# A change to a kernel

A Trainium2 kernel in Tile. Each change is traced through the code before it is run; then its result is given, and at the end why.

## The inputs

From the reference program:

~~~python
D_MODEL = 1024
BATCH = 1
SEQ = 2048
DEPTH = 1
CHUNK = 64
MIX_WIDTH = D_MODEL
RET_WIDTH = MIX_WIDTH // 2
RWKV_WIDTH = MIX_WIDTH - RET_WIDTH
RET_HEADS = 4
RET_HEAD_DIM = RET_WIDTH // RET_HEADS
RWKV_HEAD_DIM = 64
RWKV_HEADS = RWKV_WIDTH // RWKV_HEAD_DIM
DECAY_LORA = 64
AAA_LORA = 64
GATE_LORA = 128
RWKV_COLS = 3 * RWKV_WIDTH + DECAY_LORA + AAA_LORA + GATE_LORA
IN_COLS = 4 * RET_WIDTH + RWKV_COLS
N_GROUPS = 4
EXPERTS_PER_GROUP = 8
N_EXPERTS = N_GROUPS * EXPERTS_PER_GROUP
TOP_K = 2
D_EXPERT = 512
MOE_BLOCK = 128
ROPE_BASE = 10000.0
NORM_EPS = 1e-6
RET_GN_EPS = 1e-5
RWKV_GN_EPS = 64e-5
kernel_name = 'hymba_retnet_rwkv7_hiermoe_block'
_drawn_inputs = setup_inputs
def setup_inputs(seed: int = 0) -> dict:
    key = jax.random.key(seed)
    ks = jax.random.split(key, 24)
    L, D = DEPTH, D_MODEL
    nrm = lambda k, shape, s: jax.random.normal(k, shape, jnp.float32) * s
    return {
        'x': nrm(ks[0], (BATCH, SEQ, D), 1.0),
        'norm1_gain': 1.0 + nrm(ks[1], (L, D), 0.02),
        'w_in': nrm(ks[2], (L, D, IN_COLS), D ** -0.5),
        'ret_gn_gain': 1.0 + nrm(ks[3], (L, RET_WIDTH), 0.02),
        'rwkv_mu': jax.random.uniform(ks[4], (L, RWKV_COLS), jnp.float32),
        'rwkv_w0': nrm(ks[5], (L, RWKV_WIDTH), 0.5) + 0.5,
        'rwkv_w_up': nrm(ks[6], (L, DECAY_LORA, RWKV_WIDTH), 0.5 * DECAY_LORA ** -0.5),
        'rwkv_a0': nrm(ks[7], (L, RWKV_WIDTH), 0.5),
        'rwkv_a_up': nrm(ks[8], (L, AAA_LORA, RWKV_WIDTH), 0.5 * AAA_LORA ** -0.5),
        'rwkv_g_up': nrm(ks[9], (L, GATE_LORA, RWKV_WIDTH), GATE_LORA ** -0.5),
        'rwkv_k_k': 0.85 + nrm(ks[10], (L, RWKV_WIDTH), 0.05),
        'rwkv_k_a': 1.0 + nrm(ks[11], (L, RWKV_WIDTH), 0.05),
        'rwkv_r_k': nrm(ks[12], (L, RWKV_HEADS, RWKV_HEAD_DIM), 0.1),
        'rwkv_gn_gain': 1.0 + nrm(ks[13], (L, RWKV_WIDTH), 0.02),
        'w_out': nrm(ks[14], (L, MIX_WIDTH, D), MIX_WIDTH ** -0.5),
        'norm2_gain': 1.0 + nrm(ks[15], (L, D), 0.02),
        'w_route_group': nrm(ks[16], (L, D, N_GROUPS), D ** -0.5),
        'b_route_group': nrm(ks[17], (L, N_GROUPS), 0.01),
        'w_route_expert': nrm(ks[18], (L, D, N_EXPERTS), D ** -0.5),
        'b_route_expert': nrm(ks[19], (L, N_EXPERTS), 0.01),
        'w_gate': nrm(ks[20], (L, N_EXPERTS, D, D_EXPERT), D ** -0.5),
        'w_up': nrm(ks[21], (L, N_EXPERTS, D, D_EXPERT), D ** -0.5),
        'w_down': nrm(ks[22], (L, N_EXPERTS, D_EXPERT, D), D_EXPERT ** -0.5),
        'final_norm_gain': 1.0 + nrm(ks[23], (D,), 0.02),
    }
def setup_inputs(seed=0):
    import zlib
    import numpy as np
    out = dict(_drawn_inputs(seed))
    spreads = {}
    factors = {'ret_gn_gain': 13.111,
     'rwkv_k_k': 24.046,
     'rwkv_gn_gain': 14.589,
     'b_route_group': 24.42,
     'b_route_expert': 14.198,
     'final_norm_gain': 8.472,
     'norm2_gain': 4.261}
    for name, (base, spread) in spreads.items():
        noise = np.random.default_rng([zlib.crc32(name.encode()), seed]).standard_normal(out[name].shape)
        drawn = base * np.exp(spread * noise) if base else spread * noise
        out[name] = __import__('jax').numpy.asarray(drawn.astype(out[name].dtype))
    for name, factor in factors.items():
        out[name] = (out[name] * factor).astype(out[name].dtype)
    return out
~~~

## The kernel

This version passes the check below. Parts that the changes do not touch are left out, as marked.

~~~python
import math
from contextlib import ExitStack
import numpy as np
import concourse.bass as bass
import concourse.tile as tile
from concourse import mybir
F32 = mybir.dt.float32
F32R = mybir.dt.float32r
BF16 = mybir.dt.bfloat16
I32 = mybir.dt.int32
AF = mybir.ActivationFunctionType
ALU = mybir.AluOpType
AX = mybir.AxisListType
PSUM = bass.MemoryType.PSUM
DRAM = bass.MemoryType.DRAM
S = 2048
TS = 2176
D = 1024
G = 512
NG = S // G
SG = 256
C0 = math.exp(-0.5)
PRI, PRW, PRF, PRC, PRO = 9000, 6000, 6000, 7000, 0
PB = (2,) * 7 + (1, 1)
HL2 = 2
HLD = {2: 4}
FB = (3, 3, 3, 3, 2, 1, 1)
NRAW, NSP = 7, ((2, 1, 1), (2, 1, 1), (2, 1, 1))
SPLITS = ("av ap av vp", "av ap av av", "av ap av vp")
PRP, PRQ, PRN, PRA, PRM, PRT = 3000, 9000, 8, 6, 0, 0
RSC = 128.0 ** -0.5
PC = {"mu": (0, 14), "w0": (14, 4), "a0": (18, 4), "k_k": (22, 4), "k_a": (26, 4), "r_k": (30, 4),
      "gn": (34, 4), "rgn": (38, 4)}
CC = {}
def _const_blob():
    p = np.arange(128)
    parts = []
    def add(name, a):
        a = np.asarray(a, np.float32).reshape(128, -1)
        off = sum(x.shape[1] for x in parts)
        CC[name] = (off, a.shape[1])
        parts.append(a)
    same = (p[:, None] // 64 == p[None, :] // 64).astype(np.float32)
# ... lines 44 to 46 left out
    s, t = p[:, None] % 64, p[None, :] % 64
    add("maskp", np.where(p[None, :] < 64, s < t, s <= t))
    g = 1.0 - np.exp2(-5.0 - np.arange(4, dtype=np.float64))
    lg = np.log(g)
# ... lines 51 to 63 left out
def _xident():
    xi = np.zeros((4, 32, 8, 32), np.float32)
    for q in range(4):
        for r in range(8):
            xi[q, :, r, 4 * r + q] = 1.0
    return xi.reshape(128, 8, 32)
# ... lines 70 to 72 left out
    def add(name, a):
        a = np.asarray(a, np.float32)
        off[name] = (sum(x.shape[1] for x in parts), a.shape[1])
        parts.append(a)
# ... lines 77 to 80 left out
    row = lambda a: np.broadcast_to(np.asarray(a, np.float32)[None], (128, len(a)))
# ... lines 82 to 86 left out
def _rope_tables():
    half = 64
    inv = np.float32(10000.0) ** (-(np.arange(half, dtype=np.float32)) / np.float32(half))
    inv = (10000.0 ** (-np.arange(half, dtype=np.float64) / half)).astype(np.float32)
    ang = (np.arange(S, dtype=np.float32)[None, :] * inv[:, None]).astype(np.float32)
    c, s = np.cos(ang.astype(np.float64)), np.sin(ang.astype(np.float64))
    return (np.concatenate([c, c], 0).astype(np.float32), np.concatenate([s, -s], 0).astype(np.float32))
def build(tc, A, out, dbg=None, phases=3):
    nc = tc.nc
    V, SC, GP, PE, SY = nc.vector, nc.scalar, nc.gpsimd, nc.tensor, nc.sync
    es = ExitStack()
    dram = es.enter_context(tc.tile_pool(name="dram", bufs=1, space=DRAM))
    pf_d = dram.tile([14, 128, S], F32, name="pf_d")
    mx_d = dram.tile([8, 128, S], F32, name="mx_d")
    h_d = dram.tile([S, D], F32, name="h_d")
    xt_d = dram.tile([S, D], F32, name="xt_d")
    yb_d = dram.tile([2 * S, D], F32, name="yb_d")
    tab_d = dram.tile([32 * TS, 1], F32, name="tab_d")
    nl_d = dram.tile([16, 32, 32, 32], F32, name="nl_d")
    xl_d = dram.tile([16, 32, 32, 32], F32, name="xl_d")
    def mk(lab):
        if dbg is not None:
            dbg.setdefault("marks", []).append((lab, int(nc.get_next_instruction_name()[2:])))
    def mm(o, l, r, start=True, stop=True):
        PE.matmul(o, l, r, start=start, stop=stop)
    def rsqrt(pool, v, n, tag):
        y = pool.tile([128, n], F32, name=f"rs_y{n}", tag=f"rsy{n}")
        t = pool.tile([128, n], F32, name=f"rs_t{n}", tag=f"rst{n}")
        hx = pool.tile([128, n], F32, name=f"rs_h{n}", tag=f"rsh{n}")
        V.tensor_scalar(y.bitcast(I32), v.bitcast(I32), 1, None, op0=ALU.arith_shift_right)
        V.tensor_scalar(y.bitcast(I32), y.bitcast(I32), -1.0, float(0x5F3759DF), op0=ALU.mult, op1=ALU.add)
        V.tensor_scalar(hx, v, -0.5, None, op0=ALU.mult)
        for _ in range(3):
            V.tensor_tensor(t, y, y, op=ALU.mult)
            V.tensor_tensor(t, t, hx, op=ALU.mult)
            V.scalar_tensor_tensor(y, t, 1.5, y, op0=ALU.add, op1=ALU.mult)
        return y
    def split_w(hl, raw):
        SC.copy(hl[:, 0], raw)
        V.tensor_tensor(hl[:, 1], raw, hl[:, 0].bitcast(F32), op=ALU.subtract)
    def split_ps(ps, dst_h, dst_l):
        SC.copy(dst_h, ps)
        V.tensor_tensor(dst_l, ps, dst_h.bitcast(F32), op=ALU.subtract)
    rw, ga = ExitStack(), ExitStack()
    def opener(stack, side):
        return lambda n, b, **kw: stack.enter_context(tc.tile_pool(name=n, bufs=b, side=side, reuse_waits="tile", **kw))
    lp, gp = opener(rw, "left"), opener(ga, "right")
    tr, rp, sm, cp = lp("tr", 8), lp("rp", 1), lp("sm", 2), lp("cp", 1)
    pb, pr, py, pz = lp("pb", 2, space=PSUM), lp("pr", 1, space=PSUM), lp("py", 1, space=PSUM), lp("pz", 1, space=PSUM)
    gc, xp, ntp = gp("gc", 1), gp("xp", 4), gp("ntp", 1)
    wh, wr, ev, rk, rc = gp("wh", 3), gp("wr", 4), gp("ev", 3), gp("rk", 2), gp("rc", 4)
    pj, pkb = gp("pj", 2, space=PSUM), gp("pk", 1, space=PSUM)
    if True:
        cst = cp.tile([128, CST.shape[1]], F32, name="cst")
        SY.dma_start(cst, A["cst"])
        csg = gc.tile([128, CSG.shape[1]], F32, name="csg")
        SY.dma_start(csg, A["csg"])
        def cc(n, t=cst):
            o, w = CC[n]
            return t[:, o:o + w]
        ident, blk2, sel2, maskp = cc("ident"), cc("blk2"), cc("sel2"), cc("maskp")
        scanm, dmask, qdec, kdec = cc("scanm"), cc("dmask", csg), cc("qdec", csg), cc("kdec", csg)
        pcol = cp.tile([128, 42], F32, name="pcol")
        SY.dma_start(pcol, A["pcol"])
        def pcl(n, i):
            o, _ = PC[n]
            return pcol[:, o + i:o + i + 1]
        def pcr(n):
            o, w = PC[n]
            return pcol[:, o:o + w]
        pd = cp.tile([128, 14 + 4 * 4], F32, name="pd")
# ... lines 158 to 163 left out
        hrg = cp.tile([128, 4], F32, name="hrg")
        V.tensor_scalar(hrg, pcr("rgn"), 0.5, None, op0=ALU.mult)
        hrk = cp.tile([128, 4], F32, name="hrk")
        V.tensor_scalar(hrk, pcr("r_k"), 0.5, None, op0=ALU.mult)
        lw = cp.tile([128, 2, 512], F32, name="lw")
# ... lines 169 to 171 left out
        g1c = cp.tile([128, 8], F32, name="g1c")
        SY.dma_start(g1c, A["g1c"])
        prevc = cp.tile([128, 14], F32, name="prevc")
        V.memset(prevc, 0.0)
        epsn = cp.tile([128, 1], F32, name="epsn")
        V.memset(epsn, 1e-6)
        sbd = cp.tile([128, 4, 128], F32, name="sbd")
        V.memset(sbd, 0.0)
        srt = gc.tile([128, 4, 128], F32, name="srt")
        V.memset(srt, 0.0)
        inv_ = [cp.tile([128, 4, 2, 128], F32, name=f"inv{i}") for i in range(2)]
        for b_ in inv_:
            GP.memset(b_, 0.0)
        mbd = cp.tile([128, 4, 128], F32, name="mbd")
        GP.memset(mbd, 0.0)
        wbd = cp.tile([128, 4, 128], F32, name="wbd")
        GP.memset(wbd, 0.0)
        def soon():
            return tc.high_priority(offset=PRI)
        def wchunk(src):
            raw = wr.tile([128, 512], F32, name="wraw")
            SY.dma_start(raw, src)
            hl = wh.tile([128, 2, 512], F32R, name="whl")
            with soon():
                SC.copy(hl[:, 0], raw)
                V.tensor_tensor(hl[:, 1], raw, hl[:, 0].bitcast(F32), op=ALU.subtract)
            return hl
        def gemm_fm(i, nT):
            ps = pj.tile([128, 512], F32, name="pj")
            for kh in range(2):
                hl = wchunk(A["win"][i, :, kh * 512:(kh + 1) * 512])
                for k in range(4):
                    wa, wb = (hl[:, z, k * 128:(k + 1) * 128] for z in range(2))
                    n = nT[kh * 4 + k]
                    mm(ps, wa, n[:, 0], kh + k == 0, False)
                    mm(ps, wa, n[:, 1], False, False)
                    mm(ps, wb, n[:, 0], False, kh == 1 and k == 3)
            return ps
        def gemm_v(i, nT):
            ps = [pj.tile([128, 2, 256], F32, name="pj") for _ in range(2)]
            for kh in range(4):
                hl = wchunk(A["wv"][i, kh // 2, :, (kh % 2) * 512:(kh % 2 + 1) * 512])
                for q in range(2):
                    for z in range(2):
                        sl = slice((q * 2 + z) * 128, (q * 2 + z + 1) * 128)
                        for k in range(2):
                            wa, wb = (hl[:, y, k * 256:(k + 1) * 256] for y in range(2))
                            n = nT[kh * 2 + k]
                            mm(ps[q][:, z], n[:, 0, sl], wa, z + k + kh == 0, False)
                            mm(ps[q][:, z], n[:, 1, sl], wa, False, False)
                            mm(ps[q][:, z], n[:, 0, sl], wb, False, z == 1 and k == 1 and kh == 3)
            return ps
        XN = {}
        def norm_a(g):
            xs = []
            ss = sm.tile([128, 4], F32, name="ss1")
            for tt in range(4):
                r0 = g * G + tt * 128
                xt = xp.tile([128, D], F32, name="xt")
                SY.dma_start(xt, A["x"][r0:r0 + 128, :])
                sq = ev.tile([128, 512], F32, name="ev").bitcast(BF16)
# ... lines 233 to 239 left out
        def norm_b(g):
            xs, nT = XN.pop(g), []
            for k in range(8):
                ps = pj.tile([128, 512], F32, name="pj")
                for tt in range(4):
                    PE.transpose(ps[:, tt * 128:(tt + 1) * 128], xs[tt][:, k * 128:(k + 1) * 128], ident)
                n = ntp.tile([128, 2, 512], F32R, name=f"nT{k}")
# ... lines 247 to 252 left out
        def rwkv_proj(g, nT):
            for ti in (12, 13, 4, 5, 6, 7, 0, 1, 2, 3, 8, 9, 10, 11):
                ps = gemm_fm(12 + ti, nT)
                fo = ev.tile([128, 512], F32, name="ev")
# ... lines 257 to 264 left out
                elif ti == 13:
                    SC.activation(fo, fo, AF.Tanh, scale=0.5)
                    GP.tensor_scalar(fo, fo, 0.5, 0.5, op0=ALU.mult, op1=ALU.add)
                SY.dma_start(pf_d[ti, :, g * G:(g + 1) * G], fo)
        def head_center(y, nh, hd, eps, sq):
            y3 = y.rearrange("p (h d) -> p h d", h=nh)
            s1 = sm.tile([128, nh], F32, name=f"hs{nh}", tag=f"hs{nh}")
            V.tensor_reduce(s1, y3, axis=AX.X, op=ALU.add)
            V.tensor_scalar(s1, s1, -1.0 / hd, None, op0=ALU.mult)
            GP.tensor_tensor(y3, y3, s1[:, :, None].to_broadcast([128, nh, hd]), op=ALU.add)
            SC.activation(sq, y, AF.Square)
            v1 = sm.tile([128, nh], F32, name=f"hv{nh}", tag=f"hv{nh}")
            V.tensor_reduce(v1, sq.rearrange("p (h d) -> p h d", h=nh), axis=AX.X, op=ALU.add)
            V.tensor_scalar(v1, v1, 1.0 / hd, eps, op0=ALU.mult, op1=ALU.add)
            rs = rsqrt(sm, v1, nh, "hn")
            GP.tensor_tensor(y3, y3, rs[:, :, None].to_broadcast([128, nh, hd]), op=ALU.mult)
        ST, FN = {}, {}
        def rwkv_prep(u):
            t0 = u * 128
            mk(f'prep{u}')
            ar = rp.tile([128, 4, 2, 128], F32, name="ar", bufs=2)
            pt = rp.tile([128, 4, 2, 2, 128], F32, name="pt", bufs=2)
            bkt = rp.tile([128, 2, 512], F32, name="bkt", bufs=2)
            uv = rp.tile([128, 2, 512], F32, name="uv", bufs=2)
            bon = rp.tile([128, 4, 128], F32, name="bon", bufs=3)
            wc = rp.tile([128, 4, 2], F32, name="wc", bufs=2)
            def tmp(tag="tr", **kw):
                return tr.tile([128, 512], F32, name=tag, tag=tag, **kw)
            f3 = lambda x: x.rearrange("p (f t) -> p f t", f=4)
            c8 = lambda x: x.rearrange("p (c t) -> p c t", t=64)
            lo = tr.tile([128, 128], F32, name="lo", bufs=1)
            lg = tr.tile([128, 128], F32, name="lg", bufs=3)
            kt, rt, vt = tmp(), tmp(), tmp()
            SY.dma_start(lo, pf_d[12, :, t0:t0 + 128])
            SY.dma_start(lg, pf_d[13, :, t0:t0 + 128])
            for dst, b in ((kt, 4), (rt, 0), (vt, 8)):
                SY.dma_start(f3(dst), pf_d[b:b + 4, :, t0:t0 + 128].rearrange("f p t -> p f t"))
            psw = pb.tile([128, 4, 128], F32, name="pb")
            for i in range(4):
                mm(psw[:, i], lw[0:64, 0, i * 128:(i + 1) * 128], lo[0:64], i == 0, i == 3)
            psa = pb.tile([128, 4, 128], F32, name="pb")
# ... lines 306 to 308 left out
            for i in range(4):
                SC.activation(f3(sg_)[:, i], psw[:, i], AF.Tanh, bias=hw0[:, i:i + 1], scale=0.5)
                SC.activation(f3(ta)[:, i], psa[:, i], AF.Tanh, bias=ha0[:, i:i + 1], scale=0.5)
                SC.activation(f3(kkr)[:, i], f3(kt)[:, i], AF.Copy, scale=pcl("k_k", i))
                SC.activation(f3(kk2)[:, i], f3(kt)[:, i], AF.Square, scale=pcl("k_k", i))
            GP.tensor_scalar(sg_, sg_, 0.5, 0.5, op0=ALU.mult, op1=ALU.add)
            iw, wt = tmp(), sg_
            for i in range(4):
                V.tensor_tensor_scan(f3(iw)[:, i], scanm, f3(sg_)[:, i], 0.0, op0=ALU.mult, op1=ALU.add)
            SC.activation(wt, iw, AF.Exp, scale=-C0)
            SC.activation(iw, iw, AF.Exp, scale=C0)
            pss = pb.tile([128, 8], F32, name="pb")
            for i in range(4):
                mm(pss, f3(kk2)[:, i], sel2[:, i * 8:(i + 1) * 8], i == 0, i == 3)
            inv8 = sm.tile([128, 8], F32, name="inv8")
            V.tensor_scalar(inv8, pss, 2e-24, None, op0=ALU.max)
            V.reciprocal(inv8, inv8)
            SC.copy(kk2.rearrange("p (h x) -> p h x", x=64), inv8[:, :, None].to_broadcast([128, 8, 64]))
            psi = pb.tile([128, 4, 128], F32, name="pb")
            for i in range(4):
                PE.transpose(psi[:, i], f3(kk2)[:, i], ident)
            inv = kk2
            arv = ar.rearrange("p f c x -> p (f c) x")
            V.scalar_tensor_tensor(arv[:, :, 1:64], c8(kkr)[:, :, 1:64], -1.0, c8(wt)[:, :, 0:63], op0=ALU.mult, op1=ALU.mult)
            V.tensor_scalar(arv[:, :, 0:1], c8(kkr)[:, :, 0:1], -1.0, None, op0=ALU.mult)
            V.tensor_tensor(arv[:, :, 64:128], c8(rt), c8(wt), op=ALU.mult)
            V.tensor_copy(wc.rearrange("p f c -> p (f c)")[:, :, None], c8(wt)[:, :, 63:64])
            bk = tr.tile([128, 8, 128], F32, name="bk", bufs=1)
            V.tensor_tensor(inv, psi.rearrange("p f t -> p (f t)"), kkr, op=ALU.mult)
            V.scalar_tensor_tensor(inv, ta, 1.0, inv, op0=ALU.add, op1=ALU.mult)
            V.tensor_tensor(bk[:, :, 0:64], c8(inv), c8(iw), op=ALU.mult)
            for i in range(4):
                SC.activation(f3(ta)[:, i], f3(ta)[:, i], AF.Identity, bias=oka[:, i:i + 1], scale=hka[:, i:i + 1])
            GP.tensor_tensor(kt, kt, ta, op=ALU.mult)
            V.tensor_tensor(bk[:, :, 64:128], c8(kt), c8(iw), op=ALU.mult)
            for i in range(4):
                V.scalar_tensor_tensor(f3(rt)[:, i], f3(rt)[:, i], hrk[:, i:i + 1], f3(kt)[:, i], op0=ALU.mult, op1=ALU.mult)
            psb = pb.tile([128, 4, 128], F32, name="pb")
            mm(psb.rearrange("p f t -> p (f t)"), blk2, rt)
            V.tensor_tensor(bon, psb, f3(vt), op=ALU.mult)
            psv = pb.tile([128, 512], F32, name="pb")
            for i in range(4):
                PE.transpose(psv[:, i * 128:(i + 1) * 128], f3(vt)[:, i], ident)
            SC.copy(uv[64:128, 0], psv[0:64])
            SC.copy(uv[64:128, 1], psv[64:128])
            for i in range(0, 4, 2):
                for h in range(2):
                    hs = slice(h * 64, h * 64 + 64)
                    psp = pb.tile([128, 4, 128], F32, name="pb")
                    for q in range(4):
                        mm(psp[:, q], bk[hs, i * 2 + q], ar[hs, i + q // 2, q % 2], q == 0, q == 3)
                    V.tensor_tensor(pt[:, i:i + 2, :, h], psp.rearrange("p (f c) x -> p f c x", f=2),
                                    maskp[:, None, None, :].to_broadcast([128, 2, 2, 128]), op=ALU.mult)
                pst = pb.tile([128, 2, 2, 128], F32, name="pb")
                for q in range(4):
                    PE.transpose(pst[:, q % 2, q // 2], bk[:, i * 2 + q], ident)
                SC.copy(bkt[:, :, i * 128:(i + 2) * 128], pst.rearrange("p c f x -> p c (f x)"))
            mk(f'solve{u}')
            for b in range(2):
                SY.dma_start(nl_d[u, b * 16:(b + 1) * 16].rearrange("l s t -> s l t"),
                             pt[b * 32:(b + 1) * 32, :, :, :, b * 32:(b + 1) * 32].rearrange("s f c h t -> s (f c h) t"))
            ln = rp.tile([128, 32, 32], F32, name="ln")
            xl = rp.tile([128, 8, 32], F32, name="xl")
            tm = rp.tile([128, 80], F32, name="tm")
            for q in range(4):
                SY.dma_start(ln[q * 32:(q + 1) * 32], nl_d[u])
            SY.dma_start(xl, A["xident"])
            for t in range(31):
                n, r = 31 - t, t // 4 + 1
                tv = tm[:, 0:r * n].rearrange("p (s n) -> p s n", n=n)
                GP.tensor_tensor(tv, xl[:, 0:r, t:t + 1].to_broadcast([128, r, n]),
                                ln[:, t:t + 1, t + 1:32].to_broadcast([128, r, n]), op=ALU.mult)
                GP.tensor_tensor(xl[:, 0:r, t + 1:32], xl[:, 0:r, t + 1:32], tv, op=ALU.add)
            for q in range(4):
                SY.dma_start(xl_d[u].rearrange("l (r q) t -> q l r t", q=4)[q], xl[q * 32:(q + 1) * 32])
            ST[u] = (ar, pt, bkt, uv, bon, wc, lg)
        def rwkv_inv(u):
            mk(f'inv{u}')
            pt, tt = ST[u][1], inv_[u % 2]
            for i in range(4):
                GP.tensor_copy(mbd[i * 32:(i + 1) * 32, :, i * 32:(i + 1) * 32], pt[0:32, :, i // 2, i % 2, 32:64])
            t1s = rp.tile([128, 4, 32], F32, name="t1s")
            t2s = rp.tile([128, 4, 32], F32, name="t2s")
            for f in range(4):
# ... lines 393 to 399 left out
            ps = py.tile([128, 3, 4, 32], F32, name="psi")
            PE.transpose(ps[:, 0].rearrange("p f x -> p (f x)"), t1s.rearrange("p f x -> p (f x)"), ident)
            V.tensor_copy(t1s, ps[:, 0])
            for f in range(4):
                mm(ps[:, 1, f], mbd[:, f], t1s[:, f], f == 0, f == 3)
            for i in range(4):
                sl = slice(i * 32, (i + 1) * 32)
                (V.tensor_copy if i % 2 else SC.copy)(wbd[sl, :, sl], ps[sl, 1])
            for f in range(4):
                mm(ps[:, 2, f], wbd[:, f], t2s[:, f], f == 0, f == 3)
            for i in range(4):
                c, o = i // 2, (i % 2) * 64
                (V.tensor_copy if i % 2 else SC.copy)(tt[o:o + 32, :, c, o + 32:o + 64], ps[i * 32:(i + 1) * 32, 2])
        def rwkv_chain(u):
            ar, pt, bkt, uv, bon, wc, lg = ST.pop(u)
            tt = inv_[u % 2]
            mk(f'chain{u}')
            for c in range(2):
                psr = pr.tile([128, 8, 64], F32, name="psr")
                for h in range(8):
                    mm(psr[:, h], pt[64:128, h // 2, c, h % 2], uv[64:128, c, h * 64:(h + 1) * 64], h == 0, False)
                for f in range(4):
                    mm(psr[:, 2 * f:2 * f + 2], ar[:, f, c], sbd[:, f], False, f == 3)
                rs_ = rp.tile([128, 4, 64], F32, name="rs_")
                pr4 = psr.rearrange("p (f h) v -> p f h v", h=2)
                V.tensor_copy(rs_[0:64], pr4[0:64, :, 0])
                SC.copy(rs_[64:128], pr4[0:64, :, 1])
                if c == 0:
                    yt = tr.tile([128, 512], F32, name="yt", bufs=2)
                SC.copy(yt[c * 64:c * 64 + 64], psr[64:128].rearrange("p h v -> p (h v)"))
                psu = pz.tile([128, 4, 64], F32, name="psz")
                for f in range(4):
                    mm(psu[:, f], tt[:, f, c], rs_[:, f], f == 0, f == 3)
                u4 = uv[0:64, c].rearrange("p (f h v) -> p f h v", h=2, v=64)
                V.tensor_copy(u4[:, :, 0], psu[0:64])
                SC.copy(u4[:, :, 1], psu[64:128])
                pss_ = pz.tile([128, 4, 128], F32, name="psz")
                for f in range(4):
                    mm(pss_[:, f], bkt[:, c, f * 128:(f + 1) * 128], uv[:, c, f * 128:(f + 1) * 128], f == 0, f == 3)
                for q in range(2):
                    ps_, cs = slice(q * 64, q * 64 + 64), slice(q * 64, q * 64 + 64)
                    V.tensor_tensor(sbd[ps_, :, cs], sbd[ps_, :, cs], pss_[ps_, :, cs], op=ALU.add)
                    V.tensor_tensor(sbd[ps_, :, cs], sbd[ps_, :, cs], wc[ps_, :, c:c + 1].to_broadcast([64, 4, 64]), op=ALU.mult)
                psy = pz.tile([128, 8, 64], F32, name="psz")[0:64]
                for h in range(8):
                    mm(psy[:, h], pt[0:64, h // 2, c, h % 2, 64:128], uv[0:64, c, h * 64:(h + 1) * 64], h == 0, h == 7)
                dst = yt[c * 64:c * 64 + 64]
                V.tensor_tensor(dst, dst, psy.rearrange("p h v -> p (h v)"), op=ALU.add)
            FN[u] = (yt, bon, lg)
        def rwkv_fin(u):
            t0 = u * 128
            yt, bon, lg = FN.pop(u)
            f3 = lambda x: x.rearrange("p (f t) -> p f t", f=4)
            mk(f'fin{u}')
            head_center(yt, 8, 64, 64e-5, py.tile([128, 512], F32, name="psi"))
            psn = py.tile([128, 4, 128], F32, name="psi")
            for f in range(4):
                PE.transpose(psn[:, f], yt[:, f * 128:(f + 1) * 128], ident)
            mo = f3(yt)
            for f in range(4):
                V.scalar_tensor_tensor(mo[:, f], psn[:, f], pcl("gn", f), bon[:, f], op0=ALU.mult, op1=ALU.add)
            psg = py.tile([128, 4, 128], F32, name="psi")
            for f in range(4):
                mm(psg[:, f], lw[:, 1, f * 128:(f + 1) * 128], lg, f == 0, f == 3)
            V.tensor_tensor(mo, mo, psg, op=ALU.mult)
            SY.dma_start(mx_d[4:8, :, t0:t0 + 128].rearrange("f p t -> p f t"), mo)
        VT = {}
        def ret_head(g, h, nT, cs_t, sn_t):
            def rope(ps, nm):
                t1 = rk.tile([128, 512], F32, name=nm)
                t_2 = ev.tile([128, 512], F32, name="ev")
                with soon():
                    V.tensor_tensor(t1, ps, cs_t, op=ALU.mult)
                    V.tensor_tensor(t_2[0:64], ps[64:128], sn_t[64:128], op=ALU.mult)
                    V.tensor_tensor(t_2[64:128], ps[0:64], sn_t[0:64], op=ALU.mult)
                GP.tensor_tensor(t1, t1, t_2, op=ALU.add)
                return t1
            kT = rope(gemm_fm(4 + h, nT), "kT")
            qT = rope(gemm_fm(h, nT), "qT")
            gs = rk.tile([128, 512], F32, name="gs")
# ... lines 480 to 483 left out
            if h % 2 == 0:
                vtm = gc.tile([128, 4, 256], F32, name="vtm")
                ps = gemm_v(h // 2, nT)
                with soon():
                    for q in range(2):
                        SC.copy(vtm[:, 2 * q:2 * q + 2], ps[q])
                VT[0] = vtm
            mk(f'core{g}')
# ... lines 492 to 494 left out
        def core(g, h, kT, qT, gs, vtm):
            pk = pj if (g, h) == (NG - 1, 3) else pkb
            pkn = "pj" if pk is pj else "pk"
            vs = slice((h % 2) * 128, (h % 2 + 1) * 128)
            pst = pk.tile([128, 4, 128], F32, name=pkn)
            for b in range(4):
                PE.transpose(pst[:, b], kT[:, b * 128:(b + 1) * 128], ident)
            ktm = rc.tile([128, 4, 128], F32, name="rc")
            SC.activation(ktm, pst, AF.Copy, scale=kdec[:, h:h + 1])
            pss = pk.tile([128, 4, 128], F32, name=pkn)
            for b in range(4):
                bs = slice(b * 128, (b + 1) * 128)
                mm(pss[:, b], kT[:, bs], qT[:, bs], b == 0, b == 3)
            sT = rc.tile([128, 4, 128], F32, name="rc")
            V.tensor_tensor(sT, pss, dmask[:, None, h * 128:(h + 1) * 128].to_broadcast([128, 4, 128]), op=ALU.mult)
            psk = pk.tile([128, 4, 128], F32, name=pkn)
            for b in range(4):
                mm(psk[:, b], ktm[:, b], vtm[:, b, vs], b == 0, b == 3)
            sb = rc.tile([128, 4, 128], F32, name="rc")
            V.tensor_copy(sb[:, 0], srt[:, h])
            for b in range(4):
                dst = sb[:, b + 1] if b < 3 else srt[:, h]
                V.scalar_tensor_tensor(dst, sb[:, b], G128[h], psk[:, b], op0=ALU.mult, op1=ALU.add)
            psy = pk.tile([128, 512], F32, name=pkn)
            for b in range(4):
                bs = slice(b * 128, (b + 1) * 128)
                mm(psy[:, bs], qT[:, bs], sb[:, b], b == 0, b == 3)
            y = rc.tile([128, 512], F32, name="rc")
            SC.activation(y, psy, AF.Copy, scale=qdec[:, h:h + 1])
            psy = pk.tile([128, 512], F32, name=pkn)
            for b in range(4):
                mm(psy[:, b * 128:(b + 1) * 128], sT[:, b], vtm[:, b, vs], b == 0, b == 3)
            V.tensor_tensor(y, y, psy, op=ALU.add)
            head_center(y, 4, 128, 1e-5, pk.tile([128, 512], F32, name=pkn))
            psn = pk.tile([128, 512], F32, name=pkn)
            for b in range(4):
                PE.transpose(psn[:, b * 128:(b + 1) * 128], y[:, b * 128:(b + 1) * 128], ident)
            mo = rc.tile([128, 512], F32, name="rc")
# ... lines 533 to 535 left out
        for g in range(NG):
# ... lines 537 to 561 left out
            cs_t = gc.tile([128, 512], F32, name="cs_t")
            sn_t = gc.tile([128, 512], F32, name="sn_t")
# ... lines 564 to 574 left out
    if True:
        ct = k2.tile([128, CST2.shape[1]], F32, name="ct")
# ... lines 577 to 580 left out
        g2b = k2.tile([128, D], F32, name="g2b")
        SY.dma_start(g2b, A["g2"].broadcast_to([128, D]))
        wrt = k2.tile([128, 8, 36], F32, name="wrt")
        SY.dma_start(wrt, A["wr"])
        brt = k2.tile([128, 36], F32, name="brt")
        SY.dma_start(brt, A["br"].broadcast_to([128, 36]))
        wgt = k2.tile([128, 16, 2], F32, name="wgt")
        base = k2.tile([128, 32], F32, name="base")
        V.tensor_copy(base, eoff)
        g2c = k2.tile([128, 8], F32, name="g2c")
        SY.dma_start(g2c, A["g2c"])
        V.tensor_tensor(wrt, wrt, g2c[:, :, None].to_broadcast([128, 8, 36]), op=ALU.mult)
        fill = hxp.tile([128, TS // 16], F32, name="w4")
        GP.memset(fill, 8192.0)
        for i in range(4):
            SY.dma_start(tab_d.rearrange("(i p t) o -> i p (t o)", i=4, p=128)[i], fill)
        wo = [(wop7 if k == 7 else wop).tile([128, 2, 1024], F32R, name=f"wo{k}") for k in range(8)]
        for k in range(7, -1, -1):
            for hf in range(2):
                raw = mrp.tile([128, 512], F32, name="mraw")
                hs = slice(hf * 512, (hf + 1) * 512)
                SY.dma_start(raw, A["wout"][k][:, hs])
                split_w(wo[k][:, :, hs], raw)
        def w4(t):
            return rwp.tile([128, D], F32, name="raw") if t >= PRN else hxp.tile([128, D], F32, name="w4")
        def tile2(t):
            r0 = t * 128
            mT = []
            for z in range(1, -1, -1):
                raw = mrp.tile([128, 512], F32, name="mraw").rearrange("p (k t) -> p k t", k=4)
                SY.dma_start(raw, mx_d[z * 4:z * 4 + 4, :, r0:r0 + 128].rearrange("k p t -> p k t"))
                m = mtp.tile([128, 2, 4, 128], F32R, name="mT")
# ... lines 613 to 616 left out
            ps = [accr.tile([128, 512], F32, name="acc") for _ in range(2)]
            for k in range(7, -1, -1):
                ma, mb = (mT[k // 4][:, z, k % 4] for z in range(2))
                for n in range(2):
                    ns = slice(n * 512, (n + 1) * 512)
                    mm(ps[n], ma, wo[k][:, 0, ns], k == 7, False)
                    mm(ps[n], mb, wo[k][:, 0, ns], False, False)
                    mm(ps[n], ma, wo[k][:, 1, ns], False, k == 0)
            for n in range(2):
                ns = slice(n * 512, (n + 1) * 512)
                with soon():
                    V.tensor_tensor(hx[:, ns], ps[n], hx[:, ns], op=ALU.add)
            return hx
        def post(tiles):
            t0, n = tiles[0][0], len(tiles)
            ss = s2.tile([128, 2, 2], F32, name="ss")[:, 0:n]
            psl = tpp.tile([128, n, 36], F32, name="tp")
            for q, (t, hx) in enumerate(tiles):
                xT = []
                for hf in range(2):
                    ps = accl.tile([128, 4, 128], F32, name="acc") if t >= PRA else tpp.tile([128, 4, 128], F32, name="tp")
                    for k in range(4):
                        PE.transpose(ps[:, k], hx[:, (hf * 4 + k) * 128:(hf * 4 + k + 1) * 128], ident)
                    xT.append(xhp.tile([128, 4, 128], F32, name="xh"))
                    SC.copy(xT[hf], ps)
                for hf in range(2):
                    sq = xhp.tile([128, 512], BF16, name="sq", bufs=1)
# ... lines 644 to 647 left out
            def sm_(nm, *shape, dt=F32, **kw):
                return s2.tile([128, 2, *shape], dt, name=nm, **kw)[:, 0:n]
            def over(x, m):
                return x[:, :, None].to_broadcast([128, n, m])
            def row(x, m):
                return x[:, None, :].to_broadcast([128, n, m])
            v = sm_("sv")
            V.tensor_tensor(v, ss[:, :, 0], ss[:, :, 1], op=ALU.add)
# ... lines 656 to 660 left out
            def first(val, m_, iot, nm):
                m = sm_(nm + "m")
                V.tensor_reduce(m, val, axis=AX.X, op=ALU.max)
                eq = sm_(nm + "e", m_)
                V.tensor_tensor(eq, val, over(m, m_), op=ALU.is_equal)
                V.scalar_tensor_tensor(eq, eq, -64.0, row(iot, m_), op0=ALU.mult, op1=ALU.add)
                i = sm_(nm + "i")
                V.tensor_reduce(i, eq, axis=AX.X, op=ALU.min)
                V.tensor_tensor(eq, eq, over(i, m_), op=ALU.is_equal)
                return m, eq
# ... lines 671 to 676 left out
            V.tensor_reduce(gp, ge, axis=AX.X, op=ALU.add)
            gob = goh[:, :, :, None].to_broadcast([128, n, 4, 8])
            ie = sm_("ie", 4, 8, bufs=1)
            V.tensor_tensor(ie, lg[:, :, 4:36].rearrange("p n (g j) -> p n g j", g=4), gob, op=ALU.mult)
# ... lines 681 to 691 left out
            oh = s2.tile([128, 2, 2, 32], F32, name="oh", bufs=1)[:, :, 0:n]
            for j, o in enumerate((oh1, oh2)):
                V.tensor_tensor(oh[:, j].rearrange("p n (g j) -> p n g j", g=4), gob,
                                o[:, :, None, :].to_broadcast([128, n, 4, 8]), op=ALU.mult)
            os_ = sm_("os", 32, bufs=1)
            V.tensor_tensor(os_, oh[:, 0], oh[:, 1], op=ALU.add)
            psc = tpp.tile([128, n + 1, 32], F32, name="tp")
# ... lines 699 to 704 left out
            sl = s2.tile([128, 2, 2], F32, name="sl")[:, :, 0:n]
# ... lines 706 to 708 left out
            si = s2.tile([128, 2, 2], I32, name="si")[:, :, 0:n]
            V.tensor_copy(si, sl)
            for q in range(n):
                for j in range(2):
                    GP.indirect_dma_start(out=tab_d, out_offset=bass.IndirectOffsetOnAxis(ap=si[:, j, q:q + 1], axis=0),
                                          in_=tokv[:, j * 16 + t0 + q:j * 16 + t0 + q + 1], in_offset=None)
            den = sm_("den")
# ... lines 716 to 740 left out
        xbs = [xbp.tile([128, D], F32, name=f"xb{i}") for i in range(2)]
        hd1 = xbp.tile([128, 512], F32, name="hd1")
        for t in (*xbs, hd1):
            GP.memset(t, 0.0)
        zr = xbp.tile([128, 512], BF16, name="zr")
        GP.memset(zr, 0.0)
        RAW = []
        ET = mybir.EngineType
        MS = {ET.PE, ET.Activation, ET.DVE, ET.Pool}
        def raw_load(src):
            raw = rwp.tile([128, D], F32, name="raw")
            SY.dma_start(raw.rearrange("p (k c) -> p k c", k=src.shape[1]) if len(src.shape) == 3 else raw, src)
            RAW.append(raw)
        def chunk(hi, lo):
            raw = RAW.pop(0)
            hl = hlp.tile([128, 2, 1024], F32R, name="hl")
            (SC.copy if hi is SC else hi.tensor_copy)(hl[:, 0], raw)
            lo.tensor_tensor(hl[:, 1], raw, hl[:, 0].bitcast(F32), op=ALU.subtract)
            return hl
        mk("tab")
        tb = k2.tile([32, 192], F32, name="tb")
        SY.dma_start(tb, tab_d.rearrange("(e s) o -> e (s o)", e=32)[:, 0:192])
        vi, ti, pst = [], [], []
        for b in range(2):
            n = 128 - 64 * b
            ps = tpp.tile([n, 32], F32, name="tp")
            PE.transpose(ps, tb[:, b * 128:b * 128 + n], ident[0:32, 0:32])
            vi.append(k2.tile([n, 32], I32, name=f"vi{b}"))
            ti.append(k2.tile([n, 32], I32, name=f"ti{b}"))
            V.tensor_copy(vi[b], ps)
            pst.append(ps)
        def token_of(ti_, v_, n, pool_, nm):
            t = pool_.tile([v_.shape[0], n], F32, name=nm)
            V.tensor_scalar(t, v_, 2047.5, -2048.0, op0=ALU.is_gt, op1=ALU.mult)
            V.tensor_tensor(ti_, t, v_, op=ALU.add)
        for b in range(2):
            token_of(ti[b], pst[b], 32, k2, f"tif{b}")
        cnt = k2.tile([1, 4, 32], F32, name="cnt")
# ... lines 779 to 784 left out
        cni = k2.tile([1, 3, 32], I32, name="cni")
        V.tensor_copy(cni, cnt[:, 1:4])
        anyf = k2.tile([1, 1], F32, name="anyf")
        V.tensor_reduce(anyf, cnt[:, 3], axis=AX.X, op=ALU.add)
        anyi = k2.tile([1, 1], I32, name="anyi")
        V.tensor_copy(anyi, anyf)
        SPL = [[(V if a == "v" else SC, GP if b == "p" else V) for a, b in p.split()] for p in SPLITS]
        XB = {}
        def gather(i):
            e, b = divmod(i, 2)
            xb = xbs[i % 2]
            GP.indirect_dma_start(out=xb[0:128 - 64 * b], out_offset=None, in_=xt_d,
                                  in_offset=bass.IndirectOffsetOnAxis(ap=ti[b][:, e:e + 1], axis=0),
                                  bounds_check=S - 1, oob_is_err=False)
            XB[i] = xb
        XT = {}
        def turn(i, hf):
            if hf == 0:
                XT[i] = xtp.tile([128, 2, 8, 128] if i % 2 == 0 else [128, 8, 128], F32R, name=f"xT{i % 2}")
            xT, xb = XT[i], XB[i]
            ps = tpp.tile([128, 4, 128], F32, name="tp")
            hs = slice(hf * 4, hf * 4 + 4)
            for k in range(4):
                PE.transpose(ps[:, k], xb[:, (hf * 4 + k) * 128:(hf * 4 + k + 1) * 128], ident)
            if i % 2 == 0:
                split_ps(ps, xT[:, 0, hs], xT[:, 1, hs])
            else:
                split_ps(ps[:, :, 0:64], xT[:, hs, 0:64], xT[:, hs, 64:128])
        def stage_src(st):
            e, w = st
            if w < 2:
                src = A["wg" if w == 0 else "wu"][e]
                return [src[c * 256:(c + 1) * 256, :].rearrange("(k p) c -> p k c", p=128) for c in range(4)]
            return [A["wd"][e][c * 128:(c + 1) * 128, :] for c in range(4)]
# ... lines 819 to 822 left out
        SRC = [(si, c, s_) for si, st in enumerate(stages) for c, s_ in enumerate(stage_src(st))]
        CH = {si: [] for si in range(len(stages))}
        NL = [0, 0]
        def loads(n):
            while NL[0] < min(n, len(SRC)):
                raw_load(SRC[NL[0]][2])
                NL[0] += 1
        def splits(n):
            for _ in range(n):
                if NL[1] < len(SRC):
                    si, c, _s = SRC[NL[1]]
                    CH[si].append(chunk(*SPL[stages[si][1]][c]))
                    NL[1] += 1
                    loads(NL[1] + NRAW)
        HF = []
        def h_load(n, eng=SY):
            for t in range(len(HF), min(len(HF) + 2 * n, 16), 2):
                ht = hlp.tile([128, 2, D], F32, name="hl")
                eng.dma_start(ht, h_d[t * 128:(t + 2) * 128, :].rearrange("(t p) c -> p t c", p=128))
                HF.extend([ht[:, 0], ht[:, 1]])
        PS, HT, HD = {}, {}, []
        def pair(ps, lhs, hl, wa_of, nk):
            for k in range(nk):
                wa, wb = wa_of(hl, k)
                if k == 0:
                    mm(ps, lhs[:, k], wa, True, False)
                mm(ps[0:64], lhs[:, k, 0:64], wb, False, False)
                if k:
                    mm(ps, lhs[:, k], wa, False, k == nk - 1)
        def w_in(hl, k):
            return (hl[k // 2][:, z, (k % 2) * 512:(k % 2 + 1) * 512] for z in range(2))
        def w_dn(n):
            return lambda hl, k: (hl[k][:, z, n * 512:(n + 1) * 512] for z in range(2))
# ... lines 856 to 873 left out
        def mms64(st, hl, pss):
            e, w = st
            if w < 2:
                pair(pss[0], XT[2 * e + 1], hl, w_in, 8)
            else:
                for n in range(2):
                    pair(pss[n], HT[2 * e + 1], hl, w_dn(n), 4)
        def rows64(ps, dst):
            t = tmp.tile([64, 512], F32, name="lo64")
            SC.copy(t, ps[64:128])
            V.tensor_tensor(dst, ps[0:64], t, op=ALU.add)
        GT = {}
        def gate(i):
            pg = PS.pop((i, 0))[0]
            if i % 2 == 0:
                hd = hdp.tile([128, 512], F32, name="hd0")
                SC.activation(hd, pg, AF.Silu)
            else:
                hd = hd1
                rows64(pg, hd[0:64])
                SC.activation(hd[0:64], hd[0:64], AF.Silu)
            GT[i] = hd
        def hidden(i):
            hd, pu = GT.pop(i), PS.pop((i, 1))[0]
            if i % 2 == 0:
                V.tensor_tensor(hd, hd, pu, op=ALU.mult)
            else:
                up = tmp.tile([64, 512], F32, name="up")
                rows64(pu, up)
                V.tensor_tensor(hd[0:64], hd[0:64], up, op=ALU.mult)
            HD.append((i, hd))
        def hidden_turn(i, hd):
            ps = tpp.tile([128, 4, 128], F32, name="tp")
            for k in range(4):
                PE.transpose(ps[:, k], hd[:, k * 128:(k + 1) * 128], ident)
            if i % 2 == 0:
                hT = htp.tile([128, 2, 4, 128], F32R, name="hT0")
                split_ps(ps, hT[:, 0], hT[:, 1])
            else:
                hT = htp.tile([128, 4, 128], F32R, name="hT1")
                split_ps(ps[:, :, 0:64], hT[:, :, 0:64], hT[:, :, 64:128])
            HT[i] = hT
        def result(i):
            e, b = divmod(i, 2)
            pn = PS.pop((i, 2))
            if e < 30:
                yo = yop.tile([128 - 64 * b, D], F32, name=f"yo{b}")
            else:
                yo = rwp.tile([128, D], F32, name="raw")[0:128 - 64 * b]
# ... lines 923 to 930 left out
        def evict(st):
            e, w = st
            for b in range(2):
                i = 2 * e + b
                if w == 0:
                    gate(i)
                if w == 1:
                    XT.pop(i)
                    hidden(i)
                if w == 2:
                    result(i)
                    HT.pop(i)
        mk("moe")
        FL = {}
# ... lines 945 to 952 left out
        with tc.manual_schedule(engines=MS):
            for si, st in enumerate(stages):
# ... lines 955 to 961 left out
                for b in range(2):
                    PS[(2 * e + b, w)] = [(accl if b else accr).tile([128, 512], F32, name="acc") for _ in range(nps)]
# ... lines 964 to 987 left out
        gfb = k2.tile([128, D], F32, name="gfb", tag="g2b")
# ... lines 989 to 991 left out
        with tc.If(nov > 0):
            with tc.For_i(0, 32, 1) as e:
                nb = nc.values_load(cni[0:1, 2, bass.ds(e, 1)], min_val=0, max_val=15)
                with tc.For_i(0, nb, 1) as j:
                    tc_ = s2.tile([128, 1], F32, name="tc_")
                    SY.dma_start(tc_, tab_d[bass.ds(e * TS + j * 128 + 192, 128), :])
                    vo = s2.tile([128, 1], I32, name="vo")
                    to = s2.tile([128, 1], I32, name="to")
# ... lines 1000 to 1005 left out
                    xT = xtp.tile([128, 8, 128], F32, name="xT1")
                    for hf in range(2):
                        ps = tpp.tile([128, 4, 128], F32, name="tp")
# ... lines 1009 to 1011 left out
                    pgu = [accr.tile([128, 512], F32, name="acc") for _ in range(2)]
                    for m, wn in enumerate(("wg", "wu")):
                        for k in range(8):
                            w = rwp.tile([128, 512], F32, name="raw")
                            SY.dma_start(w, A[wn][bass.ds(e, 1), k * 128:(k + 1) * 128, :].rearrange("o p c -> (o p) c"))
                            mm(pgu[m], xT[:, k], w, k == 0, k == 7)
                    hd = hdp.tile([128, 512], F32, name="hd0")
                    SC.activation(hd, pgu[0], AF.Silu)
                    V.tensor_tensor(hd, hd, pgu[1], op=ALU.mult)
                    ps = tpp.tile([128, 4, 128], F32, name="tp")
                    for k in range(4):
                        PE.transpose(ps[:, k], hd[:, k * 128:(k + 1) * 128], ident)
                    hT = htp.tile([128, 4, 128], F32, name="hT1")
                    V.tensor_copy(hT, ps)
                    py_ = [accl.tile([128, 512], F32, name="acc") for _ in range(2)]
                    for k in range(4):
                        w = rwp.tile([128, D], F32, name="raw")
# ... lines 1029 to 1031 left out
                    yo = yop.tile([128, D], F32, name="yo0")
# ... lines 1033 to 1038 left out
        for NB in FB:
            ss = s2.tile([128, NB], F32, name=f"ssf{NB}")
            for i in range(NB):
                t = t0 + i
                if t >= len(HF):
                    ht = rwp.tile([128, D], F32, name="raw")
# ... lines 1045 to 1047 left out
                y1 = rwp.tile([128, D], F32, name="raw")
                y2 = rwp.tile([128, D], F32, name="raw")
# ... lines 1050 to 1088 left out
def kernel(**inputs):
# ... lines 1090 to 1094 left out
    for name, a in prepare(inputs).items():
        arrays[f"in_{name}_dram"] = a
        aps[name] = nc.dram_tensor(f"in_{name}_dram", a.shape, mybir.dt.from_np(a.dtype), kind="ExternalInput").ap()
    out = nc.dram_tensor("out_0_dram", (S, D), F32, kind="ExternalOutput").ap()
# ... lines 1099 to 1103 left out
~~~

## The check

Each version is built for the chip and then run in the instruction-level simulator with its race detector on. The run must end, and the outputs must be finite and agree with the reference within bounds. A version can fail by a data race, a semaphore race, a deadlock, NaN or inf, wrong values, a read of memory that it has not written, or a refusal by the build. The simulator fills memory that was never written with NaN and refuses most reads of bytes that still belong to an earlier tile. Tile gives a tile its slot at its first write; tiles of one tag take their slots in the order in which the code first writes them, while other ready work may be reordered; a deadlock over slots is found when the kernel is built. The race detector takes semaphore waits and drains, with what follows from them, as order. Queue order serves between TensorE's matmuls and transposes, except in the row-tile case below; on another engine it does not order a compute instruction's write after an earlier compute instruction's read, whatever the distance. It also counts as data races, when nothing orders them, two engines on one PSUM bank and 32-partition quadrant, reads included; two matmuls from different row tiles of one tiling mode into one bank and quadrant; and two Pool instructions in which different Q7 cores both read or both write the same 16 partitions, the cores being counted from each operand's start partition. A wait on an engine's compute instruction covers its earlier compute instructions. Most reads of SBUF or PSUM bytes last written under another tensor's name are refused, padding included.

## Change 1, to the kernel above

~~~diff
--- before.py
+++ after.py
@@ -336,11 +336,15 @@
             bk = tr.tile([128, 8, 128], F32, name="bk", bufs=1)
             V.tensor_tensor(inv, psi.rearrange("p f t -> p (f t)"), kkr, op=ALU.mult)
             V.scalar_tensor_tensor(inv, ta, 1.0, inv, op0=ALU.add, op1=ALU.mult)
-            V.tensor_tensor(bk[:, :, 0:64], c8(inv), c8(iw), op=ALU.mult)
+            for h in range(2):
+                hs = slice(h * 64, h * 64 + 64)
+                V.tensor_tensor(bk[hs, :, h * 64:h * 64 + 64], c8(inv)[hs], c8(iw)[hs], op=ALU.mult)
             for i in range(4):
                 SC.activation(f3(ta)[:, i], f3(ta)[:, i], AF.Identity, bias=oka[:, i:i + 1], scale=hka[:, i:i + 1])
             GP.tensor_tensor(kt, kt, ta, op=ALU.mult)
-            V.tensor_tensor(bk[:, :, 64:128], c8(kt), c8(iw), op=ALU.mult)
+            for h in range(2):
+                hs = slice(h * 64, h * 64 + 64)
+                V.tensor_tensor(bk[hs, :, 64 - h * 64:128 - h * 64], c8(kt)[hs], c8(iw)[hs], op=ALU.mult)
             for i in range(4):
                 V.scalar_tensor_tensor(f3(rt)[:, i], f3(rt)[:, i], hrk[:, i:i + 1], f3(kt)[:, i], op0=ALU.mult, op1=ALU.mult)
             psb = pb.tile([128, 4, 128], F32, name="pb")
@@ -349,24 +353,33 @@
             psv = pb.tile([128, 512], F32, name="pb")
             for i in range(4):
                 PE.transpose(psv[:, i * 128:(i + 1) * 128], f3(vt)[:, i], ident)
-            SC.copy(uv[64:128, 0], psv[0:64])
-            SC.copy(uv[64:128, 1], psv[64:128])
+            uvh = uv.rearrange("p c (f h v) -> p c f h v", h=2, v=64)
+            GP.memset(uvh[0:64, :, :, 0], 0.0)
+            GP.memset(uvh[64:128, :, :, 1], 0.0)
+            for c in range(2):
+                pv = psv[c * 64:c * 64 + 64].rearrange("p (f h v) -> p f h v", h=2, v=64)
+                SC.copy(uvh[64:128, c, :, 0], pv[:, :, 0])
+                SC.copy(uvh[0:64, c, :, 1], pv[:, :, 1])
             for i in range(0, 4, 2):
                 for h in range(2):
                     hs = slice(h * 64, h * 64 + 64)
                     psp = pb.tile([128, 4, 128], F32, name="pb")
                     for q in range(4):
                         mm(psp[:, q], bk[hs, i * 2 + q], ar[hs, i + q // 2, q % 2], q == 0, q == 3)
-                    V.tensor_tensor(pt[:, i:i + 2, :, h], psp.rearrange("p (f c) x -> p f c x", f=2),
-                                    maskp[:, None, None, :].to_broadcast([128, 2, 2, 128]), op=ALU.mult)
+                    for z in range(2):
+                        zs = slice(z * 64, z * 64 + 64)
+                        V.tensor_tensor(pt[zs, i:i + 2, :, z ^ h], psp[zs].rearrange("p (f c) x -> p f c x", f=2),
+                                        maskp[zs, None, None, :].to_broadcast([64, 2, 2, 128]), op=ALU.mult)
                 pst = pb.tile([128, 2, 2, 128], F32, name="pb")
                 for q in range(4):
                     PE.transpose(pst[:, q % 2, q // 2], bk[:, i * 2 + q], ident)
                 SC.copy(bkt[:, :, i * 128:(i + 2) * 128], pst.rearrange("p c f x -> p c (f x)"))
             mk(f'solve{u}')
             for b in range(2):
-                SY.dma_start(nl_d[u, b * 16:(b + 1) * 16].rearrange("l s t -> s l t"),
-                             pt[b * 32:(b + 1) * 32, :, :, :, b * 32:(b + 1) * 32].rearrange("s f c h t -> s (f c h) t"))
+                for h in range(2):
+                    SY.dma_start(nl_d[u, b * 16 + h:b * 16 + 16:2].rearrange("l s t -> s l t"),
+                                 pt[h * 64 + b * 32:h * 64 + b * 32 + 32, :, :, 0, b * 32:(b + 1) * 32]
+                                 .rearrange("s f c t -> s (f c) t"))
             ln = rp.tile([128, 32, 32], F32, name="ln")
             xl = rp.tile([128, 8, 32], F32, name="xl")
             tm = rp.tile([128, 80], F32, name="tm")
@@ -386,7 +399,7 @@
             mk(f'inv{u}')
             pt, tt = ST[u][1], inv_[u % 2]
             for i in range(4):
-                GP.tensor_copy(mbd[i * 32:(i + 1) * 32, :, i * 32:(i + 1) * 32], pt[0:32, :, i // 2, i % 2, 32:64])
+                GP.tensor_copy(mbd[i * 32:(i + 1) * 32, :, i * 32:(i + 1) * 32], pt[i % 2 * 64:i % 2 * 64 + 32, :, i // 2, 0, 32:64])
             t1s = rp.tile([128, 4, 32], F32, name="t1s")
             t2s = rp.tile([128, 4, 32], F32, name="t2s")
             for f in range(4):
@@ -416,8 +429,8 @@
             mk(f'chain{u}')
             for c in range(2):
                 psr = pr.tile([128, 8, 64], F32, name="psr")
-                for h in range(8):
-                    mm(psr[:, h], pt[64:128, h // 2, c, h % 2], uv[64:128, c, h * 64:(h + 1) * 64], h == 0, False)
+                for f in range(4):
+                    mm(psr[:, 2 * f:2 * f + 2], pt[:, f, c, 1], uv[:, c, f * 128:(f + 1) * 128], f == 0, False)
                 for f in range(4):
                     mm(psr[:, 2 * f:2 * f + 2], ar[:, f, c], sbd[:, f], False, f == 3)
                 rs_ = rp.tile([128, 4, 64], F32, name="rs_")
@@ -430,9 +443,9 @@
                 psu = pz.tile([128, 4, 64], F32, name="psz")
                 for f in range(4):
                     mm(psu[:, f], tt[:, f, c], rs_[:, f], f == 0, f == 3)
-                u4 = uv[0:64, c].rearrange("p (f h v) -> p f h v", h=2, v=64)
-                V.tensor_copy(u4[:, :, 0], psu[0:64])
-                SC.copy(u4[:, :, 1], psu[64:128])
+                u4 = uv[:, c].rearrange("p (f h v) -> p f h v", h=2, v=64)
+                V.tensor_copy(u4[0:64, :, 0], psu[0:64])
+                SC.copy(u4[64:128, :, 1], psu[64:128])
                 pss_ = pz.tile([128, 4, 128], F32, name="psz")
                 for f in range(4):
                     mm(pss_[:, f], bkt[:, c, f * 128:(f + 1) * 128], uv[:, c, f * 128:(f + 1) * 128], f == 0, f == 3)
@@ -442,7 +455,8 @@
                     V.tensor_tensor(sbd[ps_, :, cs], sbd[ps_, :, cs], wc[ps_, :, c:c + 1].to_broadcast([64, 4, 64]), op=ALU.mult)
                 psy = pz.tile([128, 8, 64], F32, name="psz")[0:64]
                 for h in range(8):
-                    mm(psy[:, h], pt[0:64, h // 2, c, h % 2, 64:128], uv[0:64, c, h * 64:(h + 1) * 64], h == 0, h == 7)
+                    hs = slice(h % 2 * 64, h % 2 * 64 + 64)
+                    mm(psy[:, h], pt[hs, h // 2, c, 0, 64:128], uv[hs, c, h * 64:(h + 1) * 64], h == 0, h == 7)
                 dst = yt[c * 64:c * 64 + 64]
                 V.tensor_tensor(dst, dst, psy.rearrange("p h v -> p (h v)"), op=ALU.add)
             FN[u] = (yt, bon, lg)
~~~

### Trace

1. The hunks, in order.
- `bk` first write: the `inv*iw` product goes to columns `h*64:h*64+64` on partitions `hs`.
- `bk` second write: the `kt*iw` product goes to the other 64 columns.
- `uv`: two Pool memsets and four `SC.copy` from `psv` (pool `pb`) replace two copies.
- `pt`: written per partition half `zs` into slot `z ^ h`, from `psp` and `maskp`.
- `nl_d` stores: four DMAs with a step of 2 over `l`, source slot 0.
- `mbd` copies: the source moves to partition `i % 2 * 64`, slot 0.
- `psr` (pool `pr`): four 128-row matmuls replace eight 64-row ones.
- `u4`: the odd head's U goes to partitions 64:128.
- `psy` (tag `psz`): operands now start at partition 0 or 64 by `h % 2`.
No pool, tag or tile shape changes, so no space sum is needed.

2. Is `bk` fully written? Call the products B and K. h=0: partitions 0:64 get B in 0:64 and K in `64 - 0:128 - 0` = 64:128. h=1: partitions 64:128 get B in 64:128 and K in 0:64. All four quarters are covered. Both SBUF inputs of each instruction start at the same partition, 0 or 64, which satisfies the rule for `tensor_tensor` inputs.

3. Does `pt` get the right mask? `psp[:, q]` has `bk`'s columns as partitions. For h=0 the rows are [B, K], for h=1 [K, B]. The writes: (h=0, z=0) B, slot 0, partitions 0:64; (0,1) K, slot 1, 64:128; (1,0) K, slot 1, 0:64; (1,1) B, slot 0, 64:128. So slot 0 holds B rows and slot 1 K rows. `maskp` is built from `p[:, None] % 64`, so both halves carry the same mask. With i = 0 and 2, every f, slot and half is written. One input is PSUM, one SBUF, which is legal. Each `psp` tile takes four matmuls with one `hs`, so one row tile per bank.

4. Is `uv` written before it is read? V of head 0 goes to `uvh[64:128, c, :, 0]`, V of head 1 to `uvh[0:64, c, :, 1]`; the memsets cover `uvh[0:64, :, :, 0]` and `uvh[64:128, :, :, 1]`. Four disjoint quarters make the whole tile. The memsets start at partitions 0 and 64 and name disjoint partitions, so counting cores from each start gives no 16 partitions written by two different cores across this pair. The pattern (c, f, v) is three free dims. The copies shift by 64 partitions, from `psv[0:64]` to 64:128 and from `psv[64:128]` to 0:64; all readers of `psv` are ScalarE, so no second engine reads it.

5. Is the `psr` product the same? For f, c: `pt[:, f, c, 1]` has K of head 1 on 0:64 and K of head 0 on 64:128. Columns of head 0 in `uv` are zero on 0:64 and V0 on 64:128, giving K0·V0. Columns of head 1 are V1 on 0:64 and zero on 64:128, giving K1·V1. The zeros still stand at this point: U for chunk c is written after `psr` of the same c, and c=1 uses other bytes. Flags: f=0 starts and clears the 2048-byte bank (8×64×4); f=1..3 overwrite disjoint columns; the `ar`/`sbd` matmuls add. All eight are now full 128-row matmuls.

6. Do `u4` and `pss_` agree? U0 lands on 0:64 in head-0 columns, U1 on 64:128 in head-1 columns, over the zeros; Tile orders these writes after the PE reads of the same tile. `bkt` is the transpose of `bk`: head-0 columns have rows [B0, K0], head-1 columns [K1, B1]. `uv` has [U0, V0] and [V1, U1]. The diagonal blocks that `sbd[ps_, :, cs]` reads are B0·U0+K0·V0 and K1·V1+B1·U1, as required. `psu` is read by VectorE on quadrants 0–1 and ScalarE on quadrants 2–3, different quadrants.

7. Is `nl_d` filled the same way? Old index: l = b*16 + f*4 + c*2 + h. New: `b*16 + h : b*16 + 16 : 2` has 8 entries; entry j = f*2+c lands at b*16 + h + 2j, the same l. For b=1, h=1: l = 17, 19, …, 31, source partitions 96:128, columns 32:64, which are B rows 32:64 of head 1. In `pt`, c steps 256 elements and f steps 512, so `(f c)` merges into one step of 256. The four DMAs name disjoint l.

8. The `mbd` copies. i=0: read `pt[0:32]`, write 0:32. i=1: read `pt[64:96]`, write 32:64. i=2: read 0:32 (c=1). i=3: read 64:96. The values are B of head `i % 2`, rows 0:32, as before. Cores counted from the operand start: i=0 and 2 put core 0 on 0:16, i=1 and 3 put core 0 on 64:80. Among these four copies no 16 partitions are read by different cores. Part of `rwkv_inv` is left out, so any further read of `pt` there is not judged.

9. The `psy` matmuls. The output is `pz.tile([128, 8, 64], ...)[0:64]`: 2048 bytes, one bank, quadrants 0–1. Before, all eight matmuls took operands from `0:64`. Now:
- h=0: operands on 0:64, row tile at 0, columns 0:64.
- h=1: operands on 64:128, row tile at 64, columns 64:128.
- h=4: row tile 0; h=7: row tile 64, columns 448:512.
Each has K=64, M=64, the same tiling mode. The values would be right: B0·U0 for even h, B1·U1 for odd h.

10. What orders h=0 against h=1? The Trainium skill, "TensorE: Matmul & The Clock Gate", states that the row position follows the operands' start partition and that matmuls in different row groups run concurrently. The Trainium skill, "PSUM — Partial Sum Buffer", states that different row tiles cannot access one bank at the same time, that software must synchronise them, and that disjoint columns do not avoid a collision. Tile gives two TensorE instructions on one tensor queue order only, which does not serve across row tiles. The loop has no wait, no drain and no separate PSUM tile between the eight matmuls. The waits on U0 (VectorE) and U1 (ScalarE) order producers before the matmuls, not h=0 before h=1. The check names exactly this pair as a data race.

11. Remaining: `dst` adds `psy` on VectorE after h=7, covered by a wait on the last matmul. The removed 64-row `psr` matmuls carried waits on `pt` and `uv`, which the new ones take over.

12. Weighing. Steps 2–8 close on layout, coverage and legality. The `psy` loop writes one bank and quadrant pair from alternating row tiles with nothing between, on every schedule, first at `rwkv_chain(0)`, c=0, h=0 against h=1. A build refusal of a new access pattern is possible but less likely. The forecast is a PSUM bank data race.

Verdict before the run: it fails with a data race (chance of passing: 6 in 100).

### Result

The version failed with a data race.

~~~text
PsumBankConflict: PSUM bank conflict (core 0): PE WRITE(psz_1410) and the earlier PE WRITE(psz_1410) both use PSUM bank 4, partitions 0-31, and nothing orders them: the earlier instruction is PE instruction #834 and engine PE is only synchronized with PE instructions through #823. PSUM collision: two Tensor Engine matmuls from different row tiles (stationary operands at SBUF partitions 0 and 64, tiling mode 64x64) write the same PSUM bank quadrant (partitions 0-63 and 0-63) without ordering. The PE array runs different row tiles of one tiling mode concurrently; on trn2 this is NRT error 1004 (PSUM_COLLISION) at 4 or more fp32 columns per matmul and silently wrong sums at 1-2 columns.
Prior Instruction I-1411 :  PE Matmult wait:S[DVE_49]>=254 out=[dt.float32@psz_1410_set:[[512, 64], [1, 64]]] in=[dt.float32@uv_875_set:[[1024, 64], [1, 64]], dt.float32@pt_873_set+64:[[2048, 64], [1, 64]]] start_tensor_calc=True stop_tensor_calc=False tile_size=(64, 64) tile_position=(0, 0) 
Current Instruction I-1412 :  PE Matmult out=[dt.float32@psz_1410_set+64:[[512, 64], [1, 64]]] in=[dt.float32@uv_875_set+65600:[[1024, 64], [1, 64]], dt.float32@pt_873_set+131136:[[2048, 64], [1, 64]]] start_tensor_calc=False stop_tensor_calc=False tile_size=(64, 64) tile_position=(64, 0) 
~~~

## Trying a fix

Steps 9 and 10 found this fault: I-1411 and I-1412 are the `psy` matmuls of h=0 and h=1, at row tiles (0, 0) and (64, 0), both writing `psz_1410`. The repair must put a wait between the row tiles; all PSUM banks are already allotted.

~~~diff
--- before.py
+++ after.py
@@ -454,10 +454,11 @@
                     V.tensor_tensor(sbd[ps_, :, cs], sbd[ps_, :, cs], pss_[ps_, :, cs], op=ALU.add)
                     V.tensor_tensor(sbd[ps_, :, cs], sbd[ps_, :, cs], wc[ps_, :, c:c + 1].to_broadcast([64, 4, 64]), op=ALU.mult)
-                psy = pz.tile([128, 8, 64], F32, name="psz")[0:64]
-                for h in range(8):
-                    hs = slice(h % 2 * 64, h % 2 * 64 + 64)
-                    mm(psy[:, h], pt[hs, h // 2, c, 0, 64:128], uv[hs, c, h * 64:(h + 1) * 64], h == 0, h == 7)
-                dst = yt[c * 64:c * 64 + 64]
-                V.tensor_tensor(dst, dst, psy.rearrange("p h v -> p (h v)"), op=ALU.add)
+                dst = yt[c * 64:c * 64 + 64].rearrange("p (f h v) -> p f h v", h=2, v=64)
+                for h in range(2):
+                    hs = slice(h * 64, h * 64 + 64)
+                    psy = pz.tile([128, 4, 64], F32, name="psz")[0:64]
+                    for f in range(4):
+                        mm(psy[:, f], pt[hs, f, c, 0, 64:128], uv[hs, c, f * 128 + h * 64:f * 128 + h * 64 + 64], f == 0, f == 3)
+                    V.tensor_tensor(dst[:, :, h], dst[:, :, h], psy, op=ALU.add)
             FN[u] = (yt, bon, lg)
         def rwkv_fin(u):
~~~

Each `psy` tile now has one row tile. `pz` has one slot, so the odd heads' first matmul waits for the VectorE add that read the even heads. No bank is added, and each `psz` tile is read before the next is written, so no slot cycle arises. The add becomes strided over disjoint columns. The remaining risk is a later value fault or a left-out reader of `pt`; passing is likely. Chance of passing: 87 in 100.

The patched version passed the check.

The pass confirms that the patch cures the race: VectorE's add now stands between the row tiles; it was not run on a chip. The change's layout stays, but the `psy` matmuls of the even and the odd heads can no longer overlap in the array. In the first cause, "must put a wait between the row tiles" is too strong: writing the odd heads' outputs to PSUM partitions 64:128, with a start flag of their own, would separate the quadrants without one; this was not tried.

## Why change 1 failed

The Trainium skill, "PSUM — Partial Sum Buffer", gives the deciding rule: different row tiles of one tiling mode may not write one bank and quadrant unordered, even at disjoint columns. Before the change, every `psy` operand came from `0:64`, which is one row tile, so queue order served. On a chip (not run), these 64-column outputs exceed the 4 columns at which that page reports error 1004, so harm is expected.

The trace in hindsight. Steps 9 and 10 decided it. One detail of step 4 is too broad: only two of the four `psv` copies shift partitions, c=0 of head 0 and c=1 of head 1, while the other two keep theirs; nothing in the verdict rests on it.

The patched version keeps the lines of steps 2–8 and alters only the `psy` loop and its add. In the simulator its pass bears out the layout, the coverage of `uv`, the Pool memsets and copies, and the left-out part of `rwkv_inv` flagged in step 8, though no run tested these hunks alone. It also rules out the build refusal left open in step 12.

The offsets in the message give c=0: I-1412 reads `uv` at 65600 = 64×1024 + 64, and c=1 would add 512. That the call is `rwkv_chain(0)` is likely but is not named in the message, and the calling loop is left out.

To carry over. When a change moves the start partition of a matmul's operands with K below 128, list the row tile and the PSUM bank and quadrants of every matmul in that loop and of any other that can write the same bank with no wait between. Two row tiles of one tiling mode writing one bank and quadrant need separate PSUM banks or quadrants, or a wait or drain that orders them, even at disjoint columns.
